# A change to a kernel

A Trainium2 kernel in Tile. Each change is traced through the code before it is run; then its result is given, and at the end why.

## The inputs

From the reference program:

~~~python
D_MODEL = 1024
BATCH = 1
SEQ = 512
DEPTH = 2
N_MEM = 256
RMS_EPS = 1e-6
N_SUBNORMS = 6
ML_HEADS = 4
ML_QK_DIM = D_MODEL // 2 // ML_HEADS
ML_V_DIM = D_MODEL // ML_HEADS
ML_CHUNK = 64
ML_GATE_CAP = 15.0
ML_IN_WIDTH = 2 * ML_HEADS * ML_QK_DIM + 2 * D_MODEL + 2 * ML_HEADS
SB_HEADS = 16
SB_HEAD_DIM = D_MODEL // SB_HEADS
SB_BLOCK = 128
XA_HEADS = 4
XA_HEAD_DIM = D_MODEL // XA_HEADS
D_FF = -(-8 * D_MODEL // (3 * 256)) * 256
N_ML_LAYERS = (DEPTH + 1) // 2
N_SB_LAYERS = DEPTH // 2
kernel_name = "hybrid_mlstm_stickbreak_memxattn_trunk"
_drawn_inputs = setup_inputs
def setup_inputs(seed: int = 0) -> dict:
    key = jax.random.key(seed)
    ks = jax.random.split(key, 16)
    def w(k, shape, fan_in):
        return jax.random.normal(k, shape, jnp.float32) * (fan_in ** -0.5)
    x = jax.random.normal(ks[0], (BATCH, SEQ, D_MODEL), jnp.float32)
    mem = jax.random.normal(ks[1], (BATCH, N_MEM, D_MODEL), jnp.float32)
    mem_norm_gain = 1.0 + 0.02 * jax.random.normal(ks[2], (D_MODEL,), jnp.float32)
    norm_gains = 1.0 + 0.02 * jax.random.normal(ks[3], (DEPTH, N_SUBNORMS, D_MODEL), jnp.float32)
    ml_w_in = w(ks[4], (N_ML_LAYERS, D_MODEL, ML_IN_WIDTH), D_MODEL)
    kb1, kb2 = jax.random.split(ks[5])
    b_in = 0.01 * jax.random.normal(kb1, (N_ML_LAYERS, ML_HEADS), jnp.float32)
    b_f = jnp.linspace(3.0, 6.0, ML_HEADS)[None, :] + 0.01 * jax.random.normal(kb2, (N_ML_LAYERS, ML_HEADS), jnp.float32)
    ml_b_gate = jnp.concatenate([b_in, b_f], axis=-1)
    ml_head_gain = 1.0 + 0.02 * jax.random.normal(ks[6], (N_ML_LAYERS, D_MODEL), jnp.float32)
    ml_w_out = w(ks[7], (N_ML_LAYERS, D_MODEL, D_MODEL), D_MODEL)
    sb_w_qkv = w(ks[8], (N_SB_LAYERS, D_MODEL, 3 * D_MODEL), D_MODEL)
    sb_w_out = w(ks[9], (N_SB_LAYERS, D_MODEL, D_MODEL), D_MODEL)
    xa_w_q = w(ks[10], (DEPTH, D_MODEL, D_MODEL), D_MODEL)
    xa_w_kv = w(ks[11], (DEPTH, D_MODEL, 2 * D_MODEL), D_MODEL)
    xa_w_o = w(ks[12], (DEPTH, D_MODEL, D_MODEL), D_MODEL)
    ffn_w_gate_up = w(ks[13], (DEPTH, D_MODEL, 2 * D_FF), D_MODEL)
    ffn_w_down = w(ks[14], (DEPTH, D_FF, D_MODEL), D_FF)
    return {"x": x, "mem": mem, "mem_norm_gain": mem_norm_gain, "norm_gains": norm_gains,
            "ml_w_in": ml_w_in, "ml_b_gate": ml_b_gate, "ml_head_gain": ml_head_gain, "ml_w_out": ml_w_out,
            "sb_w_qkv": sb_w_qkv, "sb_w_out": sb_w_out,
            "xa_w_q": xa_w_q, "xa_w_kv": xa_w_kv, "xa_w_o": xa_w_o,
            "ffn_w_gate_up": ffn_w_gate_up, "ffn_w_down": ffn_w_down}
def setup_inputs(seed=0):
    import zlib
    import numpy as np
    out = dict(_drawn_inputs(seed))
    spreads = {}
    factors = {}
    for name, (base, spread) in spreads.items():
        noise = np.random.default_rng([zlib.crc32(name.encode()), seed]).standard_normal(out[name].shape)
        drawn = base * np.exp(spread * noise) if base else spread * noise
        out[name] = __import__('jax').numpy.asarray(drawn.astype(out[name].dtype))
    for name, factor in factors.items():
        out[name] = (out[name] * factor).astype(out[name].dtype)
    return out
~~~

## The kernel

This version passes the check below. Lines that stand in the diff are not repeated here, as marked.

~~~python
import numpy as np
import concourse.bass as bass
import concourse.mybir as mybir
F32 = mybir.dt.float32
R = mybir.dt.float32r
BF16 = mybir.dt.bfloat16
I32 = mybir.dt.int32
AF = mybir.ActivationFunctionType
ALU = mybir.AluOpType
AX = mybir.AxisListType
PSUM = bass.MemoryType.PSUM
DRAM = bass.MemoryType.DRAM
P = 128
D = 1024
S = 512
NT = S // P
KD = D // P
NMEM = 256
EPS = 1e-6
MLH, MLK, MLV = 4, 128, 256
SBH, SBD = 16, 64
XAH, XAD = 4, 256
DFF = 2816
NF = DFF // P
GROUPS = ((0, 12), (12, 22))
BIG = 1e30
class Pair:
    def __init__(self, hi, lo):
        self.hi, self.lo = hi, lo
    def __getitem__(self, i):
        return Pair(self.hi[i], self.lo[i])
class Trunk:
    def __init__(self, tc, pools):
        self.tc, self.nc = tc, tc.nc
        self.pools = pools
        self.count = 0
    def tile(self, pool, shape, dt=F32, tag=None, **kw):
        self.count += 1
        return self.pools[pool].tile(list(shape), dt, tag=tag or pool, name=f"{tag or pool}_{self.count}", **kw)
    def big(self, *shape, dt=F32):
        return self.tile("s4", (P,) + shape, dt)
    def half(self, *shape, dt=F32):
# ... lines 43 to 52 stand in the diff
            nc.scalar.copy(pair.hi, src)
            nc.vector.tensor_tensor(out=pair.lo, in0=src, in1=pair.hi.bitcast(F32), op=ALU.subtract)
        else:
            nc.scalar.activation(pair.hi, src, AF.Copy, scale=scale)
            nc.vector.scalar_tensor_tensor(
                out=pair.lo, in0=src, scalar=scale, in1=pair.hi.bitcast(F32), op0=ALU.mult, op1=ALU.subtract
            )
    def mm3(self, out, a, b, start, stop, **kw):
        nc = self.nc
        nc.tensor.matmul(out, lhsT=a.lo, rhs=b.hi, start=start, stop=False, **kw)
        nc.tensor.matmul(out, lhsT=a.hi, rhs=b.lo, start=False, stop=False, **kw)
        nc.tensor.matmul(out, lhsT=a.hi, rhs=b.hi, start=False, stop=stop, **kw)
    def weight(self, src, shape):
        raw = self.tile("wr", (P,) + shape)
        self.last_load = self.nc.sync.dma_start(raw, src)
        w = Pair(self.tile("wh", (P,) + shape, R), self.tile("wl", (P,) + shape, R))
        self.split(w, raw)
        return w
    def w_fm(self, w, c):
        return self.weight(w[:, c : c + P].rearrange("(k p) c -> p k c", p=P), (KD, P))
    def w_tm(self, w, k, c):
        return self.weight(w[k * P : (k + 2) * P, c : c + 512].rearrange("(k p) c -> p k c", p=P), (2, 512))
    def proj_fm(self, out, w, h, n0, n1):
        for k in range(KD):
            self.mm3(out, w[:, k], h(k)[:, n0:n1], k == 0, k == KD - 1)
    def proj_tm(self, h, ntok, w, c0, nhalf, evac, ktiles=KD):
        for n in range(nhalf):
            ws = [self.w_tm(w, 2 * u, c0 + n * 512) for u in range(ktiles // 2)]
            for t in range(ntok):
                ps = self.acc()
                for k in range(ktiles):
                    self.mm3(ps, h(k)[:, t * P : (t + 1) * P], ws[k // 2][:, k % 2], k == 0, k == ktiles - 1)
                evac(n, t, ps)
    def rsqrt(self, y, v, n=1):
        nc = self.nc
        vh = self.small(n, tag=f"vh{n}")
        bits = self.small(n, I32, tag=f"vb{n}")
        nc.vector.tensor_scalar(out=vh, in0=v, scalar1=-0.5, scalar2=None, op0=ALU.mult)
        nc.vector.tensor_scalar(out=bits, in0=v.bitcast(I32), scalar1=1, scalar2=None, op0=ALU.logical_shift_right)
        nc.vector.tensor_scalar(
            out=y.bitcast(I32), in0=bits, scalar1=-1.0, scalar2=float(0x5F3759DF), op0=ALU.mult, op1=ALU.add
        )
        u = self.small(n, tag=f"vu{n}")
        for _ in range(3):
            if n == 1:
                nc.vector.tensor_scalar(out=u, in0=y, scalar1=y, scalar2=vh, op0=ALU.mult, op1=ALU.mult)
            else:
                nc.vector.tensor_tensor(out=u, in0=y, in1=y, op=ALU.mult)
                nc.vector.tensor_tensor(out=u, in0=u, in1=vh, op=ALU.mult)
            nc.vector.scalar_tensor_tensor(out=y, in0=u, scalar=1.5, in1=y, op0=ALU.add, op1=ALU.mult)
# ... lines 103 to 122 stand in the diff
        hi = [self.big(per, n, dt=R) for _ in range(KD // per)]
        lo = [self.big(per, n, dt=R) for _ in range(KD // per)]
        def at(k):
            return Pair(hi[k // per][:, k % per], lo[k // per][:, k % per])
        at.groups = [(g * per, Pair(hi[g], lo[g])) for g in range(KD // per)]
        at.per = per
        return at
# ... lines 130 to 136 stand in the diff
            per = min(dst.per, 4)
            for k in range(0, 4, per):
                k0, pair = dst.groups[(4 * b + k) // dst.per]
                o = 4 * b + k - k0
# ... lines 141 to 147 stand in the diff
                yg[t] = ys[t] if ys else self.big(D)
                ss[t] = self.small(2, tag="ss2")
            if ys:
                nc.vector.tensor_tensor(out=yg[t][:, sl], in0=ps, in1=ys[t][:, sl], op=ALU.add)
                self.sumsq(yg[t][:, sl], ss[t][:, n : n + 1])
                nc.vector.tensor_tensor(out=yg[t][:, sl], in0=yg[t][:, sl], in1=g_post[:, sl], op=ALU.mult)
            else:
# ... lines 155 to 164 stand in the diff
                nc.scalar.dma_start(out[t * P : (t + 1) * P], x)
                return
            if spill is not None:
                nc.scalar.dma_start(spill[t], x)
            self.prenorm(yg[t], x, g_pre)
            self.transpose_into(dst, t, yg[t])
        return evac
    def constants(self):
        nc = self.nc
        c = self.pools["c"]
        def diag(dt, name):
            m = c.tile([P, P], dt, name=name)
            nc.gpsimd.memset(m, 0.0)
            nc.gpsimd.affine_select(
                out=m, in_=m, compare_op=ALU.not_equal, fill=1.0, base=0, pattern=[[-1, P]], channel_multiplier=1
            )
            return m
        self.ident = diag(F32, "ident")
        self.ident_b = diag(BF16, "ident_b")
        self.above = c.tile([P, P], BF16, name="above")
        nc.gpsimd.memset(self.above, 0.0)
        nc.gpsimd.affine_select(
            out=self.above, in_=self.above, compare_op=ALU.is_ge, fill=BIG, base=0, pattern=[[1, P]], channel_multiplier=-1
        )
        self.strict = c.tile([P, P], BF16, name="strict")
        nc.gpsimd.memset(self.strict, 0.0)
        nc.gpsimd.affine_select(
            out=self.strict, in_=self.strict, compare_op=ALU.is_gt, fill=-BIG, base=0, pattern=[[1, P]], channel_multiplier=-1
        )
        tri = c.tile([P, P], F32, name="tri0")
        nc.gpsimd.memset(tri, -1.0)
        nc.gpsimd.affine_select(
            out=tri, in_=tri, compare_op=ALU.is_ge, fill=0.0, base=0, pattern=[[-1, P]], channel_multiplier=1
        )
        self.tri = c.tile([P, P], R, name="trir")
        nc.scalar.copy(self.tri, tri)
        ones = c.tile([P, P], F32, tag="tri0", name="tri1")
# ... lines 202 to 212 stand in the diff
        nc.gpsimd.memset(wg.hi.bitcast(F32), 0.0)
        nc.gpsimd.memset(wg.lo.bitcast(F32), 0.0)
        self.split(wg[:, :, 0:4], graw[:, :, 0:4])
        self.split(wg[:, :, 32:36], graw[:, :, 4:8])
        bias = self.small(1, tag="gbias")
        nc.gpsimd.memset(bias, 0.0)
# ... lines 219 to 231 stand in the diff
        mloc = self.half(S)
        ones = self.half(P)
        nc.gpsimd.memset(ones[0:4], 1.0)
        lap = self.big(6, P)
        mp = None
        for c in range(NT):
            sl = slice(c * P, (c + 1) * P)
            nc.vector.tensor_tensor_scan(nb[:, sl], ones[0:4], sp[0:4, sl], 0.0, ALU.mult, ALU.add)
        nc.vector.scalar_tensor_tensor(out=la, in0=th[0:4], scalar=15.0, in1=nb, op0=ALU.mult, op1=ALU.add)
        for c in range(NT):
            sl = slice(c * P, (c + 1) * P)
            init = 0.0 if mp is None else mp[0:4]
            nc.vector.tensor_tensor_scan(mloc[0:4, sl], la[:, sl], la[:, sl], init, ALU.max, ALU.max)
            if c < NT - 1:
                e = (c + 1) * P - 1
                mp = self.small(1, tag="mp")
                nc.vector.tensor_tensor(out=mp[0:4], in0=mloc[0:4, e : e + 1], in1=nb[:, e : e + 1], op=ALU.subtract)
        at = {}
        n = 0
        for i in range(1, NT):
            e = i * P - 1
            for j in range(i):
                dst = lap[0:4, n]
                src = at[(i - 1, j)] if j < i - 1 else la[:, j * P : (j + 1) * P]
                nc.vector.tensor_scalar(out=dst, in0=src, scalar1=nb[:, e : e + 1], scalar2=None, op0=ALU.subtract)
                at[(i, j)] = dst
                n += 1
        fl = self.half(S)
        nc.vector.tensor_tensor(out=fl[0:4], in0=nb, in1=mloc[0:4], op=ALU.subtract)
# ... lines 261 to 267 stand in the diff
        for n, ij in enumerate(order):
            nc.tensor.transpose(colps[:, 4 * n : 4 * n + 4], at[ij], self.ident[0:4, 0:4])
            col[ij] = cols[:, 4 * n : 4 * n + 4]
        floor = []
        for i in range(NT):
            n = 10 + i
            nc.tensor.transpose(colps[:, 4 * n : 4 * n + 4], fl[0:4, i * P : (i + 1) * P], self.ident[0:4, 0:4])
            floor.append(cols[:, 4 * n : 4 * n + 4])
        nc.vector.tensor_copy(cols, colps[:, 0:56])
        mrow = self.big(2, S)
        msel = self.big(2, S)
        for t_ in (mrow, msel):
            nc.gpsimd.memset(t_[0:4], 0.0)
        msel4 = [(mrow, 0), (mrow, 1), (msel, 0), (msel, 1)]
        for hh in range(MLH):
            t_, o = msel4[hh]
            nc.gpsimd.tensor_copy(t_[0:4, o], mloc[0:4])
            nc.gpsimd.affine_select(
                out=t_[0:4, o], in_=t_[0:4, o], compare_op=ALU.is_equal, fill=0.0, base=-hh, pattern=[[0, S]], channel_multiplier=1
            )
        v = []
        for t in range(NT):
            vt = Pair(self.big(MLH, 258, dt=R), self.big(MLH, 258, dt=R))
            nc.gpsimd.memset(vt.hi[:, :, 256:257].bitcast(F32), 1.0)
            nc.gpsimd.memset(vt.hi[:, :, 257:258].bitcast(F32), 0.0)
            nc.gpsimd.memset(vt.lo[:, :, 256:258].bitcast(F32), 0.0)
            v.append(vt)
        def evac_v(n, t, ps):
            self.split(v[t][:, 2 * n : 2 * n + 2, 0:256], ps.rearrange("p (a c) -> p a c", c=256))
        self.proj_tm(h, NT, w_in, 2 * QK, 2, evac_v)
        sd = {}
        odd = None
        for hh in range(MLH):
            qk = []
            for c in (0, QK):
                w = self.w_fm(w_in, c + hh * MLK)
                ps = self.acc()
                self.proj_fm(ps, w, h, 0, S)
                tl = self.big(2, S, dt=R)
                pr = Pair(tl[:, 0], tl[:, 1])
                self.split(pr, ps)
# ... lines 309 to 315 stand in the diff
                nc.tensor.matmul(md[:, c * P : (c + 1) * P], lhsT=self.ident_b, rhs=self.above, start=False, stop=c == NT - 1)
            main = Pair(self.big(1024, dt=R), self.big(1024, dt=R))
            if hh % 2 == 0:
                odd = self.big(4, 256, dt=R)
            sd[hh, 0], sd[hh, 3], sd[hh, 1] = main[:, 0:512], main[:, 512:640], main[:, 640:1024]
            o = 2 * (hh % 2)
            sd[hh, 2] = Pair(odd[:, o], odd[:, o + 1])
            for j in range(NT):
                wd = (NT - j) * P
                dec = self.half(S)
                for i in range(j, NT):
                    src = (md if i == j else mb)[:, i * P : (i + 1) * P]
# ... lines 328 to 334 stand in the diff
                )
# ... lines 336 to 352 stand in the diff
                nc.vector.scalar_tensor_tensor(
                    out=dh, in0=ps[:, 256:257], scalar=-1.0, in1=floor[t][:, hh : hh + 1], op0=ALU.mult, op1=ALU.max
                )
                nc.vector.tensor_tensor(out=dh, in0=ps[:, 256:257], in1=dh, op=ALU.max)
                self.sumsq(ps[:, 0:256], ss[:, hh : hh + 1])
                nums.append(ps)
            rinv, vv, y = self.small(4, tag="rinv"), self.small(4, tag="vv"), self.small(4, tag="y4")
            nc.vector.reciprocal(out=rinv, in_=den)
            nc.vector.tensor_tensor(out=vv, in0=ss, in1=rinv, op=ALU.mult)
            nc.vector.tensor_tensor(out=vv, in0=vv, in1=rinv, op=ALU.mult)
            nc.vector.tensor_scalar(out=vv, in0=vv, scalar1=1.0 / MLV, scalar2=EPS, op0=ALU.mult, op1=ALU.add)
            self.rsqrt(y, vv, 4)
            nc.vector.tensor_tensor(out=y, in0=y, in1=rinv, op=ALU.mult)
            o = self.big(D)
            for hh in range(MLH):
                sl = slice(hh * MLV, (hh + 1) * MLV)
                nc.vector.scalar_tensor_tensor(
# ... lines 370 to 436 stand in the diff
        g = self.gain(gain_row)
        dst = self.acts(NMEM)
        for t in range(NMEM // P):
# ... lines 440 to 457 stand in the diff
        v = [Pair(self.big(D, dt=R), self.big(D, dt=R)) for _ in range(NMEM // P)]
        def evac_v(n, t, ps):
            self.split(v[t][:, n * 512 : (n + 1) * 512], ps)
        self.proj_tm(m, NMEM // P, w_kv, D, 2, evac_v)
        return kt, v
    def cross(self, h, kv, w_q, w_o, finish):
        nc = self.nc
        kt, v = kv
        ot = []
        for hh in range(XAH):
            q = Pair(self.big(2, S, dt=R), self.big(2, S, dt=R))
            for c in range(2):
                ps = self.acc()
                self.proj_fm(ps, self.w_fm(w_q, hh * XAD + c * P), h, 0, S)
                self.split(q[:, c], ps)
            pr = self.big(NT, NMEM)
# ... lines 474 to 480 stand in the diff
                nc.vector.tensor_scalar(
                    out=mx[:, t : t + 1], in0=mx[:, t : t + 1], scalar1=-scale, scalar2=None, op0=ALU.mult
                )
                nc.scalar.activation(
                    pr[:, t], ps, AF.Exp, scale=scale, bias=mx[:, t : t + 1], accum_out=sm[:, t : t + 1]
                )
            nc.vector.reciprocal(out=sm, in_=sm)
            for t in range(NT):
# ... lines 489 to 500 stand in the diff
                o = self.big(2, S, dt=R)
                o = Pair(o[:, 0], o[:, 1])
                self.split(o, ps)
                ot.append(o)
        self.proj_tm(lambda k: ot[k], NT, w_o, 0, 2, finish)
# ... lines 506 to 517 stand in the diff
                pend = {0: banks[0:2], 1: banks[2:4]}
            for f in range(f0, f1):
# ... lines 520 to 530 stand in the diff
                self.split(o, s)
                a.append(o)
            last = gi == len(GROUPS) - 1
            nk = f1 - f0
            finish = finish_of(ys) if last else None
            if not last:
                ys = [self.big(D) for _ in range(NT)]
            for n in range(2):
                ps = [self.acc() for _ in range(NT)]
                head = nk - 8 if last else nk
                for k in range(0, head, 2):
                    w = self.w_tm(w_down, f0 + k, n * 512)
                    for t in range(NT):
                        for kk in (0, 1):
                            self.mm3(ps[t], a[k + kk][:, t * P : (t + 1) * P], w[:, kk], k + kk == 0, k + kk == nk - 1)
                ws = [self.w_tm(w_down, f0 + k, n * 512) for k in range(head, nk, 2)]
                for t in range(NT):
                    for k in range(head, nk):
                        self.mm3(
                            ps[t], a[k][:, t * P : (t + 1) * P], ws[(k - head) // 2][:, (k - head) % 2], k == 0, k == nk - 1
                        )
                    if last:
                        finish(n, t, ps[t])
                    else:
                        nc.scalar.copy(ys[t][:, n * 512 : (n + 1) * 512], ps[t])
def trunk_kernel(tc, x, mem, mem_norm_gain, norm_gains, ml_w_in, ml_b_gate, ml_head_gain, ml_w_out,
                 sb_w_qkv, sb_w_out, xa_w_q, xa_w_kv, xa_w_o, ffn_w_gate_up, ffn_w_down, out):
    nc = tc.nc
    from contextlib import ExitStack
# ... lines 560 to 567 stand in the diff
        k = Trunk(tc, pools)
        k.constants()
        x, mem, out = x[0], mem[0], out[0]
        depth = norm_gains.shape[0]
# ... lines 572 to 582 stand in the diff
        for layer in range(depth):
            j = layer // 2
            nxt = {}
            def after_mixer(n, t, ps):
                if not nxt:
                    nxt["m"] = k.memory(mem, mem_gain)
                    xs = []
                    for tt in range(NT):
                        xt = k.big(D)
                        with tc.issue_after(k.last_load.ins):
                            nc.sync.dma_start(xt, x[tt * P : (tt + 1) * P] if spill is None else spill[tt])
                        xs.append(xt)
                    nxt["xs"] = xs
                    nxt["h"] = k.acts()
                    nxt["f"] = k.boundary(xs, g(layer, 1), g(layer, 2), nxt["h"])
                nxt["f"](n, t, ps)
            if layer % 2 == 0:
                k.mlstm(h, ml_w_in[j], ml_b_gate[j : j + 1], ml_head_gain[j : j + 1], ml_w_out[j], after_mixer)
            else:
                k.stick(h, sb_w_qkv[j], sb_w_out[j], after_mixer)
            xs, h = nxt["xs"], nxt["h"]
            kv = k.memory_kv(nxt["m"], xa_w_kv[layer])
            nxt2 = {}
            def after_cross(n, t, ps):
                if not nxt2:
                    nxt2["h"] = k.acts()
                    nxt2["f"] = k.boundary(xs, g(layer, 3), g(layer, 4), nxt2["h"])
                nxt2["f"](n, t, ps)
            k.cross(h, kv, xa_w_q[layer], xa_w_o[layer], after_cross)
            h = nxt2["h"]
            nxt3 = {}
            def after_ffn(ys):
                if layer == depth - 1:
                    return k.boundary(xs, g(layer, 5), None, None, ys=ys, out=out)
                nxt3["h"] = k.acts()
                nxt3["x"] = [pools["dr"].tile([P, D], F32, name=f"spill{layer}_{t}", tag=f"spill{t}") for t in range(NT)]
                return k.boundary(xs, g(layer, 5), g(layer + 1, 0), nxt3["h"], ys=ys, spill=nxt3["x"])
            k.ffn(h, ffn_w_gate_up[layer], ffn_w_down[layer], after_ffn)
            if layer < depth - 1:
                h, spill = nxt3["h"], nxt3["x"]
_INS = ["x", "mem", "mem_norm_gain", "norm_gains", "ml_w_in", "ml_b_gate", "ml_head_gain", "ml_w_out",
        "sb_w_qkv", "sb_w_out", "xa_w_q", "xa_w_kv", "xa_w_o", "ffn_w_gate_up", "ffn_w_down"]
_OUTS = [((1, S, D), "float32")]
def kernel(**inputs):
    import concourse.bacc as _bacc
    import concourse.tile as _tile
    from concourse.bass_utils import run_bass_kernel_spmd as _run
    nc = _bacc.Bacc("TRN2", target_bir_lowering=False, num_devices=1)
    arrays, args = {}, []
    for name in _INS:
        a = np.ascontiguousarray(inputs[name])
        arrays[f"in_{name}_dram"] = a
        args.append(nc.dram_tensor(f"in_{name}_dram", a.shape, mybir.dt.from_np(a.dtype), kind="ExternalInput").ap())
    for i, (shape, dtype) in enumerate(_OUTS):
        dt = mybir.dt.from_np(np.dtype(dtype))
        args.append(nc.dram_tensor(f"out_{i}_dram", shape, dt, kind="ExternalOutput").ap())
    with _tile.TileContext(nc) as tc:
        trunk_kernel(tc, *args)
    r = _run(nc, [arrays], core_ids=[0])
    return r.results[0]["out_0_dram"]
~~~

## The check

Each version is built for the chip and then run in the instruction-level simulator with its race detector on. The run must end, and the outputs must be finite and agree with the reference within bounds. A version can fail by a data race, a semaphore race, a deadlock, NaN or inf, wrong values, a read of memory that it has not written, or a refusal by the build. The simulator fills memory that was never written with NaN and refuses most reads of bytes that still belong to an earlier tile. Tile gives a tile its slot at its first write; tiles of one tag take their slots in the order in which the code first writes them, while other ready work may be reordered; a deadlock over slots is found when the kernel is built.

## Change 1, to the kernel above

~~~diff
--- before.py
+++ after.py
@@ -43,10 +43,20 @@
         return self.tile("s2", (P,) + shape, dt)
     def small(self, n, dt=F32, tag="sm"):
         return self.tile("sm", (P, n), dt, tag=tag)
+    def banks(self, **groups):
+        self.rot = {k: [list(v), 0] for k, v in groups.items()}
+    def ps(self, b):
+        return self.tile("ps", (P, 512), tag=f"b{b}")
+    def turn_of(self, group):
+        r = self.rot[group]
+        r[1] += 1
+        return self.ps(r[0][(r[1] - 1) % len(r[0])])
     def acc(self):
-        return self.tile("pa", (P, 512))
-    def bank(self):
-        return self.tile("pb", (P, 512))
+        return self.turn_of("acc")
+    def work(self):
+        return self.turn_of("work")
+    def flip(self):
+        return self.turn_of("flip")
     def split(self, pair, src, scale=None):
         nc = self.nc
         if scale is None:
@@ -103,20 +113,37 @@
     def sumsq(self, src, acc):
         junk = self.half(src.shape[-1], dt=BF16)
         self.nc.scalar.activation(junk, src, AF.Square, accum_out=acc)
-    def rstd(self, ss, n):
-        v = self.small(1, tag="v")
+    def use_ln_exp(self):
+        self.ln_exp = self.nc.scalar.preload_act_table_set("natural_log_exp_and_others")
+        if self.other_set is not None:
+            self.after(self.ln_exp, self.other_set)
+    def after(self, a, b):
+        dep = mybir.DependencyInfo(mybir.DependencyClass.NoSync, mybir.DependencyReason.DATA)
+        self.tc.add_manual_dep(a.ins, b.ins.name, dep, reason="table set")
+    def rstd(self, ss, n, part=None):
+        nc = self.nc
+        y, vh = self.small(1, tag="rs"), self.small(1, tag="rsh")
+        b, bh = part if part else (self.eps, -0.5 * EPS)
+        nc.vector.tensor_scalar(out=vh, in0=ss, scalar1=-0.5 / n, scalar2=bh, op0=ALU.mult, op1=ALU.add)
+        self.after(nc.scalar.activation(y, ss, AF.Ln, scale=1.0 / n, bias=b), self.ln_exp)
+        nc.scalar.activation(y, y, AF.Exp, scale=-0.5)
+        u = self.small(1, tag="rsu")
+        nc.vector.tensor_scalar(out=u, in0=y, scalar1=y, scalar2=vh, op0=ALU.mult, op1=ALU.mult)
+        nc.vector.scalar_tensor_tensor(out=y, in0=u, scalar=1.5, in1=y, op0=ALU.add, op1=ALU.mult)
+        return y
+    def rstd_steps(self, ss, n):
+        v, y = self.small(1, tag="v"), self.small(1, tag="rs")
         self.nc.vector.tensor_scalar(out=v, in0=ss, scalar1=1.0 / n, scalar2=EPS, op0=ALU.mult, op1=ALU.add)
-        y = self.small(1, tag="rs")
         self.rsqrt(y, v)
         return y
     def gain(self, row):
         g = self.tile("g", (P, D))
         self.nc.gpsimd.dma_start(g, row.broadcast_to([P, D]))
         return g
-    def prenorm(self, out, x, g):
+    def prenorm(self, out, x, g, steps=False):
         ss = self.small(1, tag="ss")
         self.sumsq(x, ss)
-        r = self.rstd(ss, D)
+        r = self.rstd_steps(ss, D) if steps else self.rstd(ss, D)
         self.nc.vector.scalar_tensor_tensor(out=out, in0=x, scalar=r, in1=g, op0=ALU.mult, op1=ALU.mult)
     def acts(self, n=S):
         per = 1024 // n
@@ -130,7 +157,7 @@
     def transpose_into(self, dst, t, src):
         nc = self.nc
         for b in range(2):
-            ps = self.acc().rearrange("p (k c) -> p k c", c=P)
+            ps = self.flip().rearrange("p (k c) -> p k c", c=P)
             for k in range(4):
                 kk = 4 * b + k
                 nc.tensor.transpose(ps[:, k], src[:, kk * P : (kk + 1) * P], self.ident)
@@ -141,7 +168,7 @@
                 self.split(pair[:, o : o + per, t * P : (t + 1) * P], ps[:, k : k + per])
     def boundary(self, xs, g_post, g_pre, dst, ys=None, spill=None, out=None):
         nc = self.nc
-        yg, ss = {}, {}
+        yg, ss, part = {}, {}, {}
         def evac(n, t, ps):
             sl = slice(n * 512, (n + 1) * 512)
             if n == 0:
@@ -155,10 +182,16 @@
                 self.sumsq(ps, ss[t][:, n : n + 1])
                 nc.vector.tensor_tensor(out=yg[t][:, sl], in0=ps, in1=g_post[:, sl], op=ALU.mult)
             if n == 0:
+                b = self.small(2, tag="ssb")
+                for i, m in ((0, 1.0), (1, -0.5)):
+                    nc.vector.tensor_scalar(
+                        out=b[:, i : i + 1], in0=ss[t][:, 0:1], scalar1=m / D, scalar2=m * EPS, op0=ALU.mult, op1=ALU.add
+                    )
+                part[t] = (b[:, 0:1], b[:, 1:2])
+                if t == 0:
+                    self.use_ln_exp()
                 return
-            s = self.small(1, tag="ssum")
-            nc.vector.tensor_tensor(out=s, in0=ss[t][:, 0:1], in1=ss[t][:, 1:2], op=ALU.add)
-            r = self.rstd(s, D)
+            r = self.rstd(ss[t][:, 1:2], D, part[t])
             x = xs[t]
             nc.vector.scalar_tensor_tensor(out=x, in0=yg[t], scalar=r, in1=x, op0=ALU.mult, op1=ALU.add)
             if out is not None:
@@ -202,11 +235,16 @@
         nc.gpsimd.memset(ones, -1.0)
         self.nones = c.tile([P, P], R, name="nones")
         nc.scalar.copy(self.nones, ones)
+        self.eps = c.tile([P, 1], F32, name="eps")
+        nc.gpsimd.memset(self.eps, EPS)
+        self.other_set = None
+        self.use_ln_exp()
         self.onerow = c.tile([MLH, P], F32, name="onerow")
         nc.gpsimd.memset(self.onerow, 1.0)
     def mlstm(self, h, w_in, b_gate, head_gain, w_out, finish):
         nc = self.nc
         QK = MLH * MLK
+        self.banks(acc=(0, 1, 2, 3), work=(6, 7))
         graw = self.half(KD, 2 * MLH)
         nc.sync.dma_start(graw, w_in[:, 2 * QK + 2 * D :].rearrange("(k p) c -> p k c", p=P))
         wg = Pair(self.half(KD, 36, dt=R), self.half(KD, 36, dt=R))
@@ -219,13 +257,14 @@
         nc.gpsimd.dma_start(bias[0:4], b_gate[:, 0:MLH].rearrange("o h -> h o"))
         nc.gpsimd.dma_start(bias[32:36], b_gate[:, MLH:].rearrange("o h -> h o"))
         nc.vector.tensor_scalar(out=bias, in0=bias, scalar1=1.0 / 15.0, scalar2=None, op0=ALU.mult)
-        gps = self.bank()
+        gps = self.work()
         for k in range(KD):
             self.mm3(gps[0:36], wg[:, k], h(k), k == 0, k == KD - 1)
         th = self.half(S)
-        nc.scalar.activation(th[0:36], gps[0:36], AF.Tanh, scale=1.0 / 15.0, bias=bias[0:36])
+        self.other_set = nc.scalar.activation(th[0:36], gps[0:36], AF.Tanh, scale=1.0 / 15.0, bias=bias[0:36])
+        self.use_ln_exp()
         sp = self.half(S)
-        nc.scalar.activation(sp[0:4], th[32:36], AF.Exp, scale=-15.0)
+        self.after(nc.scalar.activation(sp[0:4], th[32:36], AF.Exp, scale=-15.0), self.ln_exp)
         nc.scalar.activation(sp[0:4], sp[0:4], AF.Ln, bias=1.0)
         rows = self.big(2, S)
         nb, la = rows[0:4, 0], rows[0:4, 1]
@@ -261,7 +300,7 @@
         nc.scalar.activation(fl[0:4], fl[0:4], AF.Exp)
         for i in range(NT):
             at[(i, i)] = la[:, i * P : (i + 1) * P]
-        colps = self.bank()
+        colps = self.ps(7)
         cols = self.pools["c"].tile([P, 56], F32, tag="cols", name=f"cols{self.count}")
         col = {}
         order = [(i, j) for i in range(NT) for j in range(i + 1)]
@@ -309,7 +348,7 @@
                 qk.append(pr)
             q, k = qk
             t_, o = msel4[hh]
-            mb, md = self.bank(), self.bank()
+            mb, md = self.ps(4), self.ps(5)
             nc.tensor.matmul(mb, lhsT=self.onerow, rhs=t_[0:4, o], start=True, stop=True)
             nc.tensor.matmul(md, lhsT=self.onerow, rhs=t_[0:4, o], start=True, stop=False)
             for c in range(NT):
@@ -328,7 +367,7 @@
                     nc.scalar.activation(
                         dec[:, (i - j) * P : (i - j + 1) * P], src, AF.Exp, scale=-1.0, bias=col[(i, j)][:, hh : hh + 1]
                     )
-                ps = self.bank()
+                ps = self.work()
                 self.mm3(ps[:, 0:wd], k[:, j * P : (j + 1) * P], q[:, j * P :], True, True)
                 nc.vector.scalar_tensor_tensor(
                     out=dec[:, 0:wd], in0=ps[:, 0:wd], scalar=MLK**-0.5, in1=dec[:, 0:wd], op0=ALU.mult, op1=ALU.mult
@@ -336,17 +375,12 @@
                 self.split(sd[hh, j], dec[:, 0:wd])
         hg = self.gain(head_gain)
         og = [self.big(D) for _ in range(NT)]
-        def evac_o(n, t, ps):
-            sl = slice(n * 512, (n + 1) * 512)
-            nc.scalar.activation(og[t][:, sl], ps, AF.Sigmoid)
-            nc.gpsimd.tensor_tensor(out=og[t][:, sl], in0=og[t][:, sl], in1=hg[:, sl], op=ALU.mult)
-        self.proj_tm(h, NT, w_in, 2 * QK + D, 2, evac_o)
         dst = self.acts()
-        for t in range(NT):
+        def heads(t):
             den, ss = self.small(4, tag="den"), self.small(4, tag="ss4")
             nums = []
             for hh in range(MLH):
-                ps = self.bank()
+                ps = self.work()
                 for j in range(t + 1):
                     self.mm3(ps[:, 0:258], sd[hh, j][:, (t - j) * P : (t - j + 1) * P], v[j][:, hh], j == 0, j == t)
                 dh = den[:, hh : hh + 1]
@@ -370,67 +404,123 @@
                     out=o[:, sl], in0=nums[hh][:, 0:256], scalar=y[:, hh : hh + 1], in1=og[t][:, sl], op0=ALU.mult, op1=ALU.mult
                 )
             self.transpose_into(dst, t, o)
+        def evac_o(n, t, ps):
+            sl = slice(n * 512, (n + 1) * 512)
+            self.other_set = nc.scalar.activation(og[t][:, sl], ps, AF.Sigmoid)
+            nc.gpsimd.tensor_tensor(out=og[t][:, sl], in0=og[t][:, sl], in1=hg[:, sl], op=ALU.mult)
+            if n == 1:
+                heads(t)
+        self.banks(acc=(0, 1, 2), work=(3, 4, 5, 6), flip=(7,))
+        self.proj_tm(h, NT, w_in, 2 * QK + D, 2, evac_o)
         self.proj_tm(dst, NT, w_out, 0, 2, finish)
     def stick(self, h, w_qkv, w_out, finish):
         nc = self.nc
-        self.tc.keep_in_program_order(nc.scalar.preload_act_table_set("natural_log_exp_and_others"))
+        self.banks(acc=(0, 1, 2, 7), flip=(3, 4))
         v = [Pair(self.big(D, dt=R), self.big(D, dt=R)) for _ in range(NT)]
         def evac_v(n, t, ps):
             self.split(v[t][:, n * 512 : (n + 1) * 512], ps)
         self.proj_tm(h, NT, w_qkv, 2 * D, 2, evac_v)
+        half = [slice(0, SBD), slice(SBD, P)]
+        def project(p):
+            ps = self.ps(5)
+            self.proj_fm(ps, self.w_fm(w_qkv, D + p * P), h, 0, S)
+            k, qh, ql = self.big(2, S, dt=R), self.big(2, S, dt=R), self.half(S, dt=R)
+            for e in range(2):
+                own, other = half[e], half[1 - e]
+                nc.scalar.copy(k[own, e], ps[own])
+                nc.vector.tensor_tensor(out=k[other, e], in0=ps[own], in1=k[own, e].bitcast(F32), op=ALU.subtract)
+            ps = self.ps(5)
+            self.proj_fm(ps, self.w_fm(w_qkv, p * P), h, 0, S)
+            scale = SBD**-0.5
+            for e in range(2):
+                own, other = half[e], half[1 - e]
+                nc.scalar.activation(qh[own, e], ps[own], AF.Copy, scale=scale)
+                nc.scalar.activation(qh[other, e], ps[own], AF.Copy, scale=scale)
+                nc.vector.scalar_tensor_tensor(
+                    out=ql[own], in0=ps[own], scalar=scale, in1=qh[own, e].bitcast(F32), op0=ALU.mult, op1=ALU.subtract
+                )
+            return k, qh, ql
+        def scores(bank, parts, qk):
+            k, qh, ql = qk
+            z = self.ps(bank)
+            first = None
+            for e, j, c in parts:
+                wd = (NT - j) * P
+                own = half[e]
+                zz = z[:, c : c + wd]
+                kj = slice(j * P, (j + 1) * P)
+                i = nc.tensor.matmul(
+                    zz, lhsT=k[own, e, kj], rhs=ql[own, j * P :], start=first is None, stop=False, skip_group_check=True
+                )
+                if first is None:
+                    first = i
+                else:
+                    self.after(i, first)
+                nc.tensor.matmul(zz, lhsT=k[:, e, kj], rhs=qh[:, e, j * P :], start=False, stop=False, skip_group_check=True)
+                nc.tensor.matmul(
+                    z[:, c : c + P], lhsT=self.ident_b, rhs=self.strict, start=False, stop=True, skip_group_check=True
+                )
+            return z[:, 0 : c + wd]
+        def softplus(z):
+            n = z.shape[-1]
+            s = self.half(S)[:, 0:n]
+            nc.vector.tensor_scalar(out=s, in0=z, scalar1=30.0, scalar2=None, op0=ALU.min)
+            nc.scalar.activation(s, s, AF.Exp)
+            self.after(nc.scalar.activation(s, s, AF.Ln, bias=1.0), self.ln_exp)
+            nc.vector.tensor_tensor(out=s, in0=z, in1=s, op=ALU.max)
+            t = self.big(2, S, dt=R) if n == S else self.half(2, n, dt=R)
+            self.split(Pair(t[:, 0], t[:, 1]), s)
+            return Pair(t[:, 0], t[:, 1])
+        def subtract(z, mat, sp):
+            for part in (sp.lo, sp.hi):
+                nc.tensor.matmul(z, lhsT=mat, rhs=part, start=False, stop=True, skip_group_check=True)
+        def weights(z):
+            n = z.shape[-1]
+            a, t = self.half(S)[:, 0:n], self.big(2, S, dt=R) if n == S else self.half(2, n, dt=R)
+            nc.scalar.activation(a, z, AF.Exp)
+            nc.scalar.activation(t[:, 0], z, AF.Exp)
+            nc.vector.tensor_tensor(out=t[:, 1], in0=a, in1=t[:, 0].bitcast(F32), op=ALU.subtract)
+            return Pair(t[:, 0], t[:, 1])
         ot = []
+        qk = project(0)
         for p in range(KD):
-            ps = self.acc()
-            self.proj_fm(ps, self.w_fm(w_qkv, p * P), h, 0, S)
-            q = self.big(2, S, dt=R)
-            q = Pair(q[:, 0], q[:, 1])
-            self.split(q, ps, scale=SBD**-0.5)
-            ps = self.acc()
-            self.proj_fm(ps, self.w_fm(w_qkv, D + p * P), h, 0, S)
-            k = self.big(2, S, dt=R)
-            k = Pair(k[:, 0], k[:, 1])
-            self.split(k, ps)
-            o = self.big(2, S, dt=R)
-            o = Pair(o[:, 0], o[:, 1])
+            z, sp = {}, {}
+            for e in range(2):
+                for b, parts in (("c", ((e, 2, 0),)), ("b", ((e, 1, 0), (e, 3, 384))), ("a", ((e, 0, 0),))):
+                    z[b, e] = scores({"a": 0, "b": 2, "c": 4}[b] + (2 if (b, e) == ("c", 1) else e), parts, qk)
+                    sp[b, e] = softplus(z[b, e])
+            if p % 2 == 0:
+                op = self.big(2, S)
+            o = op[:, p % 2]
+            for e in range(2):
+                sp1, sp3, sp2 = sp["b", e][:, 0:384], sp["b", e][:, 384:512], sp["c", e]
+                zc, zb, za = z["c", e], z["b", e], z["a", e]
+                subtract(zc, self.tri, sp2)
+                subtract(zc[:, 128:256], self.nones, sp3)
+                ac = weights(zc)
+                subtract(zb, self.tri, sp["b", e])
+                subtract(zb[:, 128:384], self.nones, sp2)
+                subtract(zb[:, 256:384], self.nones, sp3)
+                ab = weights(zb)
+                subtract(za, self.tri, sp["a", e])
+                subtract(za[:, 128:512], self.nones, sp1)
+                subtract(za[:, 256:512], self.nones, sp2)
+                subtract(za[:, 384:512], self.nones, sp3)
+                aa = weights(za)
+                av = self.ps(7)
+                for j, a in ((2, ac), (1, ab[:, 0:384]), (3, ab[:, 384:512]), (0, aa)):
+                    self.mm3(av[:, j * P :], v[j][:, p * P : (p + 1) * P], a, j == 2, j == 0, skip_group_check=True)
+                nc.scalar.copy(o[half[e]], av[half[e]])
             ot.append(o)
-            for e in range(2):
-                rows = slice(e * SBD, (e + 1) * SBD)
-                sp31, sp2, sp0 = self.big(2, S, dt=R), self.half(2, 256, dt=R), None
-                av = self.acc()
-                sps = {
-                    3: Pair(sp31[:, 0, 0:128], sp31[:, 1, 0:128]),
-                    1: Pair(sp31[:, 0, 128:512], sp31[:, 1, 128:512]),
-                    2: Pair(sp2[:, 0], sp2[:, 1]),
-                }
-                for j in range(NT - 1, -1, -1):
-                    wd = (NT - j) * P
-                    z = self.bank()[:, 0:wd]
-                    self.mm3(z, k[rows, j * P : (j + 1) * P], q[rows, j * P :], True, False, skip_group_check=True)
-                    nc.tensor.matmul(z[:, 0:P], lhsT=self.ident_b, rhs=self.strict, start=False, stop=True, skip_group_check=True)
-                    s = self.half(S)[:, 0:wd]
-                    nc.scalar.activation(s, z, AF.Abs)
-                    nc.scalar.activation(s, s, AF.Exp, scale=-1.0)
-                    nc.scalar.activation(s, s, AF.Ln, bias=1.0)
-                    nc.vector.scalar_tensor_tensor(out=s, in0=z, scalar=0.0, in1=s, op0=ALU.max, op1=ALU.add)
-                    if j == 0:
-                        sp0 = self.big(2, S, dt=R)
-                        sps[0] = Pair(sp0[:, 0], sp0[:, 1])
-                    self.split(sps[j], s)
-                    for jj in range(NT - 1, j, -1):
-                        for part in (sps[jj].lo, sps[jj].hi):
-                            nc.tensor.matmul(
-                                z[:, (jj - j) * P :], lhsT=self.nones, rhs=part, start=False, stop=True, skip_group_check=True
-                            )
-                    for part in (sps[j].lo, sps[j].hi):
-                        nc.tensor.matmul(z, lhsT=self.tri, rhs=part, start=False, stop=True, skip_group_check=True)
-                    a = self.half(S)[:, 0:wd]
-                    nc.scalar.activation(a, z, AF.Exp)
-                    ap = Pair(self.half(S, dt=R)[:, 0:wd], self.half(S, dt=R)[:, 0:wd])
-                    self.split(ap, a)
-                    self.mm3(
-                        av[:, j * P :], v[j][:, p * P : (p + 1) * P], ap, j == NT - 1, j == 0, skip_group_check=True
-                    )
-                self.split(o[rows], av[rows])
+            if p + 1 < KD:
+                qk = project(p + 1)
+        os_ = []
+        for o in ot:
+            t = self.big(2, S, dt=R)
+            os_.append(Pair(t[:, 0], t[:, 1]))
+            self.split(os_[-1], o)
+        ot = os_
+        self.banks(acc=(5, 6, 0), flip=(7,))
         self.proj_tm(lambda k: ot[k], NT, w_out, 0, 2, finish)
     def memory(self, mem, gain_row):
         nc = self.nc
@@ -440,18 +530,19 @@
             m = self.big(D)
             with self.tc.issue_after(self.last_load.ins):
                 nc.sync.dma_start(m, mem[t * P : (t + 1) * P])
-            self.prenorm(m, m, g)
+            self.prenorm(m, m, g, steps=True)
             self.transpose_into(dst, t, m)
         return dst
     def memory_kv(self, m, w_kv):
         nc = self.nc
         kt = []
+        self.banks(acc=(0, 1, 2), work=(3, 4, 5, 6), flip=(7,))
         for hh in range(XAH):
             tl = self.big(2, 2, NMEM, dt=R)
             pr = Pair(tl[:, 0], tl[:, 1])
             for c in range(2):
                 w = self.w_fm(w_kv, hh * XAD + c * P)
-                ps = self.bank()[:, 0:NMEM]
+                ps = self.work()[:, 0:NMEM]
                 self.proj_fm(ps, w, m, 0, NMEM)
                 self.split(pr[:, c], ps)
             kt.append(pr)
@@ -474,7 +565,7 @@
             mx, sm = self.small(4, tag="mx"), self.small(4, tag="xs")
             scale = XAD**-0.5
             for t in range(NT):
-                ps = self.bank()[:, 0:NMEM]
+                ps = self.work()[:, 0:NMEM]
                 for c in range(2):
                     self.mm3(ps, q[:, c, t * P : (t + 1) * P], kt[hh][:, c], c == 0, c == 1)
                 nc.vector.tensor_reduce(out=mx[:, t : t + 1], in_=ps, axis=AX.X, op=ALU.max)
@@ -489,12 +580,12 @@
                 nc.vector.tensor_scalar(out=pr[:, t], in0=pr[:, t], scalar1=sm[:, t : t + 1], scalar2=None, op0=ALU.mult)
             pt = Pair(self.big(2, S, dt=R), self.big(2, S, dt=R))
             for c in range(2):
-                ps = self.bank()
+                ps = self.flip()
                 for t in range(NT):
                     nc.tensor.transpose(ps[:, t * P : (t + 1) * P], pr[:, t, c * P : (c + 1) * P], self.ident)
                 self.split(pt[:, c], ps)
             for c in range(2):
-                ps = self.bank()
+                ps = self.work()
                 for m in range(2):
                     o0 = hh * XAD + c * P
                     self.mm3(ps, v[m][:, o0 : o0 + P], pt[:, m], m == 0, m == 1)
@@ -506,12 +597,13 @@
     def ffn(self, h, w_gu, w_down, finish_of):
         nc = self.nc
         ys = None
+        self.banks(acc=(0, 1, 2, 7), work=(3, 4, 5, 6), flip=(3, 4))
         for gi, (f0, f1) in enumerate(GROUPS):
             a = []
             pend = {}
             if gi == 0:
                 units = [self.w_fm(w_gu, c * DFF + f * P) for f in (0, 1) for c in (0, 1)]
-                banks = [self.bank() for _ in units]
+                banks = [self.work() for _ in units]
                 for n0 in (0, 256):
                     for w, ps in zip(units, banks):
                         self.proj_fm(ps[:, n0 : n0 + 256], w, h, n0, n0 + 256)
@@ -520,11 +612,11 @@
                 if f in pend:
                     gp, up = pend[f]
                 else:
-                    gp, up = self.bank(), self.bank()
+                    gp, up = self.work(), self.work()
                     self.proj_fm(gp, self.w_fm(w_gu, f * P), h, 0, S)
                     self.proj_fm(up, self.w_fm(w_gu, DFF + f * P), h, 0, S)
                 s = self.half(S)
-                nc.scalar.activation(s, gp, AF.Silu)
+                self.other_set = nc.scalar.activation(s, gp, AF.Silu)
                 nc.vector.tensor_tensor(out=s, in0=s, in1=up, op=ALU.mult)
                 o = self.big(2, S, dt=R)
                 o = Pair(o[:, 0], o[:, 1])
@@ -560,8 +652,8 @@
     with ExitStack() as es:
         pools = {}
         for name, bufs, space in (
-            ("c", 1, None), ("sm", 4, None), ("g", 2, None), ("wr", 2, None), ("wh", 5, None), ("wl", 5, None),
-            ("s2", 8, None), ("s4", 31, None), ("pa", 4, PSUM), ("pb", 4, PSUM), ("dr", 1, DRAM),
+            ("c", 1, None), ("sm", 4, None), ("g", 2, None), ("wr", 3, None), ("wh", 5, None), ("wl", 5, None),
+            ("s2", 8, None), ("s4", 31, None), ("ps", 1, PSUM), ("dr", 1, DRAM),
         ):
             kw = {} if space is None else {"space": space}
             pools[name] = es.enter_context(tc.tile_pool(name=name, bufs=bufs, **kw))
@@ -572,11 +664,12 @@
         mem_gain = mem_norm_gain.rearrange("(o d) -> o d", o=1)
         def g(layer, i):
             return k.gain(norm_gains[layer, i : i + 1])
+        k.banks(flip=(6, 7))
         g0 = g(0, 0)
         h = k.acts()
         for t in range(NT):
             xt = k.big(D)
-            nc.sync.dma_start(xt, x[t * P : (t + 1) * P])
+            (nc.sync if t == 0 else nc.scalar).dma_start(xt, x[t * P : (t + 1) * P])
             k.prenorm(xt, xt, g0)
             k.transpose_into(h, t, xt)
         spill = None
~~~

### Trace

1. Hunks in order.
- Helpers: PSUM tiles now have tags `b0`..`b7` in pool `ps`; `acc`, `work` and `flip` rotate over lists set by `banks`.
- `rstd`: Ln, Exp and one Newton step, tags `rs`, `rsh`, `rsu`; `rstd_steps` keeps the old form; `use_ln_exp` and `after` add NoSync edges.
- `transpose_into` takes `flip`.
- `boundary`: new tag `ssb`, `part[t]`, `ssum` removed.
- `constants`: `eps` tile, first preload.
- `mlstm`: bank lists, `colps` b7, `mb`/`md` b4/b5, `heads(t)` called from `evac_o`.
- `stick`: rewritten with `project`, `scores`, `softplus`, `subtract`, `weights`, `op`, `os_`.
- `memory`, `memory_kv`, `cross`, `ffn`: bank groups only, plus `steps=True` and `other_set`.
- Pools: `wr` 2 to 3, `pa`/`pb` become `ps` with one buf. `x` loads for t>0 move to the scalar queue.

2. SBUF space, per partition. A `wr` tile is 8×128×4 = 4096 B, so the change adds 4096 B. `wr` is 12288, `wh` and `wl` 40960, `s4` 31×4096 = 126976 (larger if the 4×258×4 = 4128 B `vt` sizes the tag: 127968), `s2` 16384, `g` 8192. The sum is 204800 to 205792 B. Constants: `ident`, `tri0`, `trir`, `nones`, `onerow` 512 each, three bf16 masks 256 each, `cols` 224, `eps` about 32: 3584 B. Running total at most 209376 B. About 22 `sm` tags × 4 bufs × 32 B add about 2800 B, giving about 212200 B. The Trainium skill, "SBUF — State Buffer", gives about 208 KiB usable, 212992 B. It fits, by under 1 KiB. PSUM is eight tags of one 2 KiB bank, exactly eight banks.

3. `rstd`. With v = ss/n + b, y0 = exp(−0.5 ln v), and vh = −0.5·ss/n + bh = −0.5v. Then u = y²·vh and y = (u+1.5)·y, which is the Newton step. In `boundary`, b0 = ss0/D + EPS and b1 = −0.5·b0, so v = (ss0+ss1)/D + EPS. `ssb` and `ss2` each need four live tiles for t = 0..3, and `sm` has four bufs. `self.eps` is set by `memset` in `constants` before the first `prenorm`.

4. Bank groups exist when asked for? The prologue sets `flip`. `mlstm` first sets `acc` and `work`, and its first `transpose_into` comes after the second `banks` call, which has `flip=(7,)`. `cross` inherits the lists of `memory_kv`. `stick` ends with `acc` and `flip`, all that `after_mixer` uses. No key is missing.

5. PSUM slots in `mlstm`. `gps` is b6; `colps` is b7 and is freed by `tensor_copy(cols, ...)`; the next `work` tiles go b7, b6. `heads` holds four `nums` in b3..b6 while `acc` uses 0..2 and `flip` 7. In `ffn`, `work` is finished before `flip=(3, 4)` is used in `finish`, and the four `ps` sit in 0, 1, 2, 7.

6. `s4` pressure from moving `heads` into `evac_o`. At `heads(0)`: `h` 8, `v` 8, `main` 8, `odd` 2, `og` 4 make 30, and `o` makes 31. `h` stays live for the n = 1 matmuls of t = 1..3, and `dst` needs 8 more. Do they wait in a cycle? The remaining matmuls need only `acc` banks and loaded `ws`; their evacuation is the Sigmoid into `og`, already allocated at n = 0. They are ready work and can be reordered ahead, after which `h` frees 8 slots for `dst`. `heads(1)` needs b3..b6, freed by the writes into `o` of t = 0. Its `o` follows the `dst` writes in tag order, when `og[0]` and `o(0)` free. The chain drains.

7. `s4` in `stick`. `h` 8 and `v` 8 stay until p = 7. At p = 6: `op` 4, `k` and `qh` 2, `sp` b and a for both heads 4, giving 26. `ab` and `aa` add 2, giving 28 of 31. `s2`: `ql`, two `sp["c"]`, a passing `s` or `a`, and `ac` stay under 8.

8. Banks in `scores`: c0 is 4, b0 is 2, a0 is 0, c1 is 4+2 = 6, b1 is 3, a1 is 1. `project` uses 5 and `av` 7. All are distinct.

9. Layout of `project`. `k[:, e]` holds hi on `own` and lo on `other`; `qh[:, e]` holds q hi on both halves. The full matmul gives khi·qhi + klo·qhi, and the 64-row one gives khi·qlo: the three terms of `mm3`. All partitions of `k`, `qh` and `ql` are written over e = 0, 1. Is the shifted output `k[other, e]` legal? The SBUF input `k[own, e]` is the only SBUF input, and `ps[own]` is the only PSUM input, so the two-SBUF-input quadrant rule does not apply. On an output 64 partitions away the Trainium skill does not say; the starts are quadrant-aligned.

10. Written-bits in bank b. Part (e,1,0) starts with `start=True` on columns 0:384, on all 128 output partitions. The Trainium skill, "PSUM — Partial Sum Buffer", states that this clears the bits of the whole bank, and that a later matmul without the flag overwrites where bits are clear. Part (e,3,384) has `start=False`, so it must follow; `self.after(i, first)` orders it. Its first matmul overwrites 384:512 and the rest accumulate.

11. Row tiles. For e = 1 the 64-row matmul sits at rows 64..127, and the next matmul into the same bank uses all 128 rows. The page's collision concerns different row tiles of one tiling mode; a full-array matmul overlaps those rows and is another mode. In b1, a full matmul lies between the two 64-row ones, which share a row tile. The two heads write different banks.

12. Suffix sums. zc covers queries 256..511 and takes `sp3` (queries 384..511) at 128:256. zb columns 128:384 are queries 256..511 (`sp2`, width 256), and 256:384 take `sp3`. `tri` over all of zb handles blocks 1 and 3 column by column. za takes `sp1`, `sp2`, `sp3` at 128, 256, 384. All widths match. The `softplus` reads of z precede `subtract` as tracked write-after-read on one tile.

13. `softplus`: max(z, ln(1+exp(min(z,30)))). Masked z = −1e30 gives exp 0, ln 1 = 0, max 0; `weights` gives exp(−1e30) = 0. No inf arises.

14. `av` order: j = 2 starts on 256:512; j = 1 on 128:512 overwrites 128:256 and adds elsewhere; j = 3 adds on 384:512; j = 0 overwrites 0:128. Each overlaps the j = 2 columns, so the tile dependencies keep them behind the start. `o[half[e]]` is written for both e before `split(os_[-1], o)`.

15. Manual edges. Each preload follows an earlier Tanh, Sigmoid or Silu, and each Ln follows a preload traced earlier, so edges run forward only. At `after_mixer` in the `mlstm` layer the preload follows the last Sigmoid, which needs nothing from the boundary.

16. No step reaches a fault. The riskiest new access is the `start=False` write into columns 384:512 of bank b, closed by `self.after(i, first)`. The residual risks are the thin SBUF margin, the builder's view of the partition-shifted outputs, and the `s4` squeeze of step 6. The forecast is a pass.

Verdict before the run: it passes the check (chance of passing: 62 in 100).

### Result

The version passed the check.

## Why change 1 passed

A near version failed with a data race:

~~~text
PsumBankConflict: PSUM bank conflict (core 0): PE WRITE(b4_1135_6690) and the earlier PE WRITE(b4_1135_6690) both use PSUM bank 6, partitions 0-31, and nothing orders them: the earlier instruction is PE instruction #3968 and engine PE is only synchronized with PE instructions through #3958. PSUM collision: two Tensor Engine matmuls from different row tiles (stationary operands at SBUF partitions 0 and 64, tiling mode 64x128) write the same PSUM bank quadrant (partitions 0-127 and 0-127) without ordering. The PE array runs different row tiles of one tiling mode concurrently; on trn2 this is NRT error 1004 (PSUM_COLLISION) at 4 or more fp32 columns per matmul and silently wrong sums at 1-2 col [cut]
~~~

From that version to this one (the hunks that bear on the fault; 2 others are left out):

~~~diff
--- before.py
+++ after.py
@@ -430,5 +430,5 @@
                 nc.scalar.copy(k[own, e], ps[own])
                 nc.vector.tensor_tensor(out=k[other, e], in0=ps[own], in1=k[own, e].bitcast(F32), op=ALU.subtract)
-            ps = self.ps(6)
+            ps = self.ps(5)
             self.proj_fm(ps, self.w_fm(w_qkv, p * P), h, 0, S)
             scale = SBD**-0.5
@@ -483,36 +485,29 @@
         qk = project(0)
         for p in range(KD):
-            zc = scores(4, ((0, 2, 0), (1, 2, 256)), qk)
-            spc = softplus(zc)
-            zb, za, spb, spa = [None, None], [None, None], [None, None], [None, None]
+            z, sp = {}, {}
             for e in range(2):
-                zb[e] = scores(2 + e, ((e, 1, 0), (e, 3, 384)), qk)
-                spb[e] = softplus(zb[e])
-                za[e] = scores(e, ((e, 0, 0),), qk)
-                spa[e] = softplus(za[e])
+                for b, parts in (("c", ((e, 2, 0),)), ("b", ((e, 1, 0), (e, 3, 384))), ("a", ((e, 0, 0),))):
+                    z[b, e] = scores({"a": 0, "b": 2, "c": 4}[b] + (2 if (b, e) == ("c", 1) else e), parts, qk)
+                    sp[b, e] = softplus(z[b, e])
             if p % 2 == 0:
                 op = self.big(2, S)
             o = op[:, p % 2]
-            ac = None
             for e in range(2):
-                sp1, sp3, sp2 = spb[e][:, 0:384], spb[e][:, 384:512], spc[:, e * 256 : (e + 1) * 256]
-                if e == 0:
-                    subtract(zc, self.tri, spc)
-                    subtract(zc[:, 128:256], self.nones, sp3)
-                    subtract(zc[:, 384:512], self.nones, spb[1][:, 384:512])
-                    ac = weights(zc)
-                subtract(zb[e], self.tri, spb[e])
-                subtract(zb[e][:, 128:384], self.nones, sp2)
-                subtract(zb[e][:, 256:384], self.nones, sp3)
-                ab = weights(zb[e])
-                subtract(za[e], self.tri, spa[e])
-                subtract(za[e][:, 128:512], self.nones, sp1)
-                subtract(za[e][:, 256:512], self.nones, sp2)
-                subtract(za[e][:, 384:512], self.nones, sp3)
-                aa = weights(za[e])
+                sp1, sp3, sp2 = sp["b", e][:, 0:384], sp["b", e][:, 384:512], sp["c", e]
+                zc, zb, za = z["c", e], z["b", e], z["a", e]
+                subtract(zc, self.tri, sp2)
+                subtract(zc[:, 128:256], self.nones, sp3)
+                ac = weights(zc)
+                subtract(zb, self.tri, sp["b", e])
+                subtract(zb[:, 128:384], self.nones, sp2)
+                subtract(zb[:, 256:384], self.nones, sp3)
+                ab = weights(zb)
+                subtract(za, self.tri, sp["a", e])
+                subtract(za[:, 128:512], self.nones, sp1)
+                subtract(za[:, 256:512], self.nones, sp2)
+                subtract(za[:, 384:512], self.nones, sp3)
+                aa = weights(za)
                 av = self.ps(7)
-                for j, a in (
-                    (2, ac[:, e * 256 : (e + 1) * 256]), (1, ab[:, 0:384]), (3, ab[:, 384:512]), (0, aa),
-                ):
+                for j, a in ((2, ac), (1, ab[:, 0:384]), (3, ab[:, 384:512]), (0, aa)):
                     self.mm3(av[:, j * P :], v[j][:, p * P : (p + 1) * P], a, j == 2, j == 0, skip_group_check=True)
                 nc.scalar.copy(o[half[e]], av[half[e]])
~~~

The most exposed place is `scores`, whose first matmul per part uses a 64-row stationary operand, `lhsT=k[own, e, kj]`: partitions 0..63 for e = 0, 64..127 for e = 1. The rule comes from the message and from the Trainium skill, "PSUM — Partial Sum Buffer": different row tiles of one tiling mode may not write one bank and quadrant unordered.

The near version put both heads in one tile: `zc = scores(4, ((0, 2, 0), (1, 2, 256)), qk)`. The message names `b4_1135_6690` for both writes, with stationary operands at partitions 0 and 64, which fits the two 64-row matmuls of that call. Disjoint columns, 0:256 and 256:512, `self.after(i, first)` and the two full-array matmuls traced between them did not order the pair. The message says bank 6 because a tag number is not a physical bank.

This version gives every tile a single head: `{"a": 0, "b": 2, "c": 4}[b] + (2 if (b, e) == ("c", 1) else e)` yields tags 4, 2, 0 for e = 0 and 6, 3, 1 for e = 1. Moving the q projection to `self.ps(5)` frees tag 6. The kernel before the change took a fresh `z = self.bank()` per head and block, which protected it. The simulator pass settles nothing about the chip; that was not run.

The trace in hindsight. Steps 8 and 11 decided it: "The two heads write different banks." Step 16 ranked another access as riskiest. Step 11 also leaned on "a full matmul lies between"; in the near version two were traced between and the conflict still came, so only the shared row tile closes that case.

Step 2 sums correctly: the listed terms 12288, 40960, 126976, 16384 and 8192 give 204800, and 127968 in place of 126976 gives 205792; its "About 22 `sm` tags" was an estimate. Step 15 overstates with "Each preload follows an earlier Tanh, Sigmoid or Silu": the first preload, in `constants`, is traced with `self.other_set = None` and gets no such edge.

The result settles the space margin, the partition-shifted outputs and the `s4` squeeze for the build and the simulator.

To carry over. When a change packs several accumulation groups into one PSUM tile, list the start partition of each partial-height stationary operand that writes that tile. Operands from different row tiles of one tiling mode that write one bank and quadrant need separate PSUM tiles, or a wait or an explicit drain between them, whatever columns they write.
